# A change to a kernel

A Trainium2 kernel in raw Bass. Each change is traced through the code before it is run; then its result is given, and at the end why.

## The inputs

From the reference program:

~~~python
D_MODEL = 1024
BATCH = 1
SEQ = 512
DEPTH = 2
CHUNK = 64
N_MIXERS = 4
HEAD_DIM = 64
ROT_DIM = HEAD_DIM // 4
ROPE_THETA = 500000.0
NORM_EPS = 1e-6
QBLK = 128
NEG_INF = -1e30
A_HEADS = D_MODEL // HEAD_DIM
A_KV_HEADS = 4
WINDOW = 128
WIN_CHUNKS = WINDOW // CHUNK
B_HEADS = D_MODEL // (2 * HEAD_DIM)
C_HEADS = D_MODEL // HEAD_DIM
C_LOOKBACK = 8
MAX_REL = 256
D_HEADS = D_MODEL // HEAD_DIM
D_KV_HEADS = 4
IDX_HEADS = 8
IDX_DIM = 64
TOPK_MAX = 256
D_FF = 2816
CONV_W = 3
A_IN = (A_HEADS + 2 * A_KV_HEADS) * HEAD_DIM
B_IN = 3 * B_HEADS * 2 * HEAD_DIM
C_IN = 3 * C_HEADS * HEAD_DIM
D_IN = (D_HEADS + 2 * D_KV_HEADS) * HEAD_DIM + IDX_HEADS * IDX_DIM + IDX_DIM + IDX_HEADS
kernel_name = 'hybrid_chunk_causal_interleaved_trunk'
_drawn_inputs = setup_inputs
def setup_inputs(seed: int = 0) -> dict:
    key = jax.random.key(seed)
    ks = iter(jax.random.split(key, 32))
    f32 = jnp.float32
    def w(shape, fan_in):
        return jax.random.normal(next(ks), shape, f32) * fan_in ** -0.5
    def gain(shape):
        return 1.0 + 0.02 * jax.random.normal(next(ks), shape, f32)
    def small(shape, sc):
        return sc * jax.random.normal(next(ks), shape, f32)
    na, nb, nc, nd = (_n_layers_of(i) for i in range(N_MIXERS))
    x = jax.random.normal(next(ks), (BATCH, SEQ, D_MODEL), f32)
    offset = jax.random.randint(next(ks), (BATCH, 1), 0, 4096, dtype=jnp.int32)
    positions = (offset + jnp.arange(SEQ, dtype=jnp.int32)[None, :]).astype(jnp.int32)
    return {
        'x': x,
        'positions': positions,
        'attn_norm': gain((DEPTH, D_MODEL)),
        'ffn_norm': gain((DEPTH, D_MODEL)),
        'ffn_w_up': w((DEPTH, D_MODEL, 2 * D_FF), D_MODEL),
        'ffn_conv_w': w((DEPTH, CONV_W, D_FF), CONV_W),
        'ffn_conv_b': small((DEPTH, D_FF), 0.02),
        'ffn_w_down': w((DEPTH, D_FF, D_MODEL), D_FF),
        'a_w_in': w((na, D_MODEL, A_IN), D_MODEL),
        'a_sinks': small((na, A_HEADS), 0.5),
        'a_w_out': w((na, A_HEADS * HEAD_DIM, D_MODEL), A_HEADS * HEAD_DIM),
        'b_w_in': w((nb, D_MODEL, B_IN), D_MODEL),
        'b_lam_q1': small((nb, HEAD_DIM), 0.1),
        'b_lam_k1': small((nb, HEAD_DIM), 0.1),
        'b_lam_q2': small((nb, HEAD_DIM), 0.1),
        'b_lam_k2': small((nb, HEAD_DIM), 0.1),
        'b_subln': gain((nb, 2 * HEAD_DIM)),
        'b_w_out': w((nb, B_HEADS * 2 * HEAD_DIM, D_MODEL), B_HEADS * 2 * HEAD_DIM),
        'c_w_in': w((nc, D_MODEL, C_IN), D_MODEL),
        'c_rel_bias': small((nc, C_HEADS, 2 * MAX_REL + 1), 0.1),
        'c_w_out': w((nc, C_HEADS * HEAD_DIM, D_MODEL), C_HEADS * HEAD_DIM),
        'd_w_in': w((nd, D_MODEL, D_IN), D_MODEL),
        'd_idx_knorm': gain((nd, IDX_DIM)),
        'd_w_out': w((nd, D_HEADS * HEAD_DIM, D_MODEL), D_HEADS * HEAD_DIM),
        'final_norm': gain((D_MODEL,)),
    }
def setup_inputs(seed=0):
    import zlib
    import numpy as np
    out = dict(_drawn_inputs(seed))
    spreads = {}
    factors = {'attn_norm': 2.726,
     'ffn_conv_b': 3.625,
     'a_sinks': 64.0,
     'b_lam_q2': 190.151,
     'b_subln': 49.122,
     'final_norm': 23.215}
    for name, (base, spread) in spreads.items():
        noise = np.random.default_rng([zlib.crc32(name.encode()), seed]).standard_normal(out[name].shape)
        drawn = base * np.exp(spread * noise) if base else spread * noise
        out[name] = __import__('jax').numpy.asarray(drawn.astype(out[name].dtype))
    for name, factor in factors.items():
        out[name] = (out[name] * factor).astype(out[name].dtype)
    return out
~~~

## The kernel

This version passes the check below. Parts that the changes do not touch are left out, as marked.

~~~python
from contextlib import ExitStack
from itertools import chain
import math
import concourse.bass as bass
from concourse import mybir
P = 128
T = 512
NT = T // P
D = 1024
KC = D // P
HD = 64
UW = 384
# ... lines 13 to 15 left out
EPS = 1e-6
NEG = -1e30
SCALE = HD ** -0.5
# ... lines 19 to 29 left out
for _name, _n, _cols, _dmas, _cut in (
        ("attnA", UA, KC * UW, 3, 4), ("outA", OB, KC * ODC * P, 1, 4),
        ("up0", FB, KC * 2 * P, 2, 1), ("down0", FB, D, 1, 2),
        ("attnB", UB, KC * UW, 3, 4), ("outB", OB, KC * ODC * P, 1, 4),
        ("up1", FB, KC * 2 * P, 2, 1), ("down1", FB, D, 1, 2)):
# ... lines 35 to 40 left out
R_CONVW, R_CONVB, R_ATTN, R_FFN, R_SUBLN, R_ALL = 0, 66, 88, 96, 104, 105
# ... lines 42 to 49 left out
class Chain:
    def __init__(self, eng, sem):
        self.eng, self.sem, self.base, self.k = eng, sem, 0, 0
    def link(self, ins):
        ins.then_inc(self.sem, 1)
        self.k += 1
        self.eng.wait_ge(self.sem, self.base + self.k)
# ... lines 57 to 59 left out
    def enter(self, r, per, at=0):
        self.start, self.per = self.base + self.k - per * at, per
        self.base, self.k = r * per + self.start, 0
    def leave(self, turns):
        assert self.k == self.per, (self.k, self.per)
        self.base, self.k = self.start + self.per * turns, 0
def trunk(nc, x, positions, attn_norm, ffn_norm, ffn_w_up, ffn_conv_w, ffn_conv_b, ffn_w_down,
# ... lines 67 to 69 left out
    with ctx:
        def sb(name, shape, dt=F32, stack=ctx):
            return stack.enter_context(nc.sbuf_tensor(name, shape, dt))
        def sem(name):
            return ctx.enter_context(nc.semaphore(name))
# ... lines 75 to 80 left out
        y_ss, y_bias, y_rstd = nb[:, :, 0:2], sd[:, 0, :], sd[:, 1, :]
        h_hi = sb("h_hi", [P, KC, T], F32R)
        h_lo = sb("h_lo", [P, KC, T], F32R)
        w_hi = sb("w_hi", [P, 2, KC * UW], F32R)
        w_lo = sb("w_lo", [P, 2, KC * UW], F32R)
        xT = sb("xT", [P, KC, T])
        raw = sb("raw", [P, 2, KC * UW])
        htmp = sb("htmp", [P, 2, T])
        sq = sb("sq", [P, 2, T])
        rstd = sb("rstd", [P, T])
# ... lines 91 to 97 left out
        gain_end = htmp[:, :, :]
# ... lines 99 to 104 left out
        with ExitStack() as st:
            ot_hi = sb("ot_hi", [P, KC, T], F32R, st)
            ot_lo = sb("ot_lo", [P, KC, T], F32R, st)
            qk = sb("qk", [P, NT, UW], F32, st)
            qt_hi = sb("qt_hi", [P, 3, T], F32R, st)
            qt_lo = sb("qt_lo", [P, 3, T], F32R, st)
# ... lines 111 to 113 left out
            pt_hi = sb("pt_hi", [P, 2, T], F32R, st)
            pt_lo = sb("pt_lo", [P, 2, T], F32R, st)
        with ExitStack() as st:
            u_all = sb("u_all", [P, FB, T], F32, st)
            u_align = sb("u_align", [P, 64], F32, st)
            u_hi = sb("u_hi", [P, 2, T], F32R, st)
            u_lo = sb("u_lo", [P, 2, T], F32R, st)
            conv = sb("conv", [P, 2, T], F32, st)
            gated = sb("gated", [P, 2, T], F32, st)
            normed = sb("normed", [P, 2, T], F32, st)
            ssacc = sb("ssacc", [P, T], F32, st)
        with ExitStack() as st:
            x_tok = sb("x_tok", [P, NT, D], F32, st)
# ... lines 127 to 139 left out
        ps = ctx.enter_context(nc.psum_tensor("ps", [P, 8, T], F32))
# ... lines 141 to 154 left out
        ident_done = sem("ident_done")
        pos_done = sem("pos_done")
        posT_tr = sem("posT_tr")
        posT_done = sem("posT_done")
        ang_done = sem("ang_done")
        trig_done = sem("trig_done")
        vecT_tr = sem("vecT_tr")
        vecT_done = sem("vecT_done")
        lam_sum = sem("lam_sum")
        lam_exp = sem("lam_exp")
        x_tr0 = sem("x_tr0")
        x_ready0 = sem("x_ready0")
        hhi_done0 = sem("hhi_done0")
        hlo_done0 = sem("hlo_done0")
        x_tr = sem("x_tr")
        x_sq = sem("x_sq")
        x_ready = sem("x_ready")
        sq_done = sem("sq_done")
        ss_done = sem("ss_done")
        ms_done = sem("ms_done")
        ln_done = sem("ln_done")
        rstd_done = sem("rstd_done")
        hhi_done = sem("hhi_done")
        hlo_done = sem("hlo_done")
        proj_done = sem("proj_done")
        proj_out = sem("proj_out")
        rope_done = sem("rope_done")
        vlo_done = sem("vlo_done")
        vhi2_done = sem("vhi2_done")
        vlo2_done = sem("vlo2_done")
        tr_done = sem("tr_done")
        thi_done = sem("thi_done")
        tlo_done = sem("tlo_done")
        ptr_done = sem("ptr_done")
        phi_done = sem("phi_done")
        plo_done = sem("plo_done")
        s_done = sem("s_done")
        nb_done = sem("nb_done")
        exp_done = sem("exp_done")
        p_done = sem("p_done")
        pv_done = sem("pv_done")
        ohi_done = sem("ohi_done")
        olo_done = sem("olo_done")
        osq_done = sem("osq_done")
        oms_done = sem("oms_done")
        oln_done = sem("oln_done")
        orstd_done = sem("orstd_done")
        otmp_done = sem("otmp_done")
        oproj_done = sem("oproj_done")
        up_done = sem("up_done")
        conv_done = sem("conv_done")
        silu_done = sem("silu_done")
        u_done = sem("u_done")
        uhi_done = sem("uhi_done")
        ulo_done = sem("ulo_done")
        down_used = sem("down_used")
        down_done = sem("down_done")
        y_sq = sem("y_sq")
        y_based = sem("y_based")
# ... lines 214 to 219 stand in the diff
        stored = sem("stored")
        dve_self = sem("dve_self")
        def first_x(kc, t=None):
            if t is None:
                return ps[:, 4 + kc // 2, (kc % 2) * 2 * P:(kc % 2 + 1) * 2 * P]
            return ps[:, 4 + kc // 2, (kc % 2 * 2 + t % 2) * P:(kc % 2 * 2 + t % 2 + 1) * P]
        def pair_cols(pair):
            return slice(pair * 2 * P, (pair + 1) * 2 * P)
        def qk_bank(u, c):
            return (TB, 2, 3)[c] if isinstance(u, int) and u == 0 else TB
        def pj(u, t):
            return t if isinstance(u, int) and u == 0 else PJ[t % 2]
        def values(kind, dst, s, t, bank):
            src = ps[:, bank, 2 * P:UW]
            if kind == "B":
                return dst[:, s, t, :], src
            return (dst[:, s, t, :].rearrange("p (c d) -> p c d", c=2),
                    src[:, HD:].unsqueeze(1).broadcast_to((P, 2, HD)))
        def probs(kind, dst, t):
            if kind == "B":
                n = (t + 1) * P
                return dst[:, t % 2, 0:n], ps[:, s_bank(t), 0:n]
            return dst[:, 0, :], ps[:, s_bank(t), :]
        def outputs_a(dst, u, t, e):
            rows = slice(e * HD, (e + 1) * HD)
            src = ps[:, OBK, :].rearrange("p (j e c q) -> p e c j q", j=2, e=2, c=2)
            return (dst[rows, 2 * u:2 * u + 2, t * P:(t + 1) * P].rearrange("p c (j q) -> p c j q", j=2),
                    src[rows, e, :, :, :])
        def keys_of(tensor, rows, t, j):
            blocks = tensor[rows, 2, :].rearrange("p (b k) -> p b k", b=2 * NT)
            step = NT if j or t == 0 else NT - 1
            return blocks[:, t:t + step + 1:step, :]
        def keys_by_parity(ap):
            return ap.rearrange("p (par t k) -> p t par k", par=2, t=NT)
        def shifted(kept, tensor, u, half):
            rows = slice(half * HD, (half + 1) * HD)
            return (kept[rows, 1, 0:(NT - 1) * P].rearrange("p (t d) -> p t d", t=NT - 1),
                    tensor[rows, u % 2, 1 - half:NT - half, :])
        def head_queries(tensor):
            return tensor[:, 0:2, :].rearrange("p c t -> p (c t)").rearrange("p (g c q) -> p g c q", g=2 * NT, c=2)
        block = ctx.enter_context(nc.Block())
        def first(ph):
            return PHASES[ph][0]
        def n_blocks(ph):
            return PHASES[ph][1]
        def landed(ph, s, turn):
            return PHASES[ph][4] + 16 * PHASES[ph][3] * (turn + 1)
        def cols(ph):
            return PHASES[ph][2]
        def parts(ph):
            return PHASES[ph][5]
        def part_done(ph, i, c=None):
            n = parts(ph)
            return i * n + (PHASES[ph][6] + (n if c is None else c + 1))
        def turn_of(ph, i, c):
            return (c + 2) % 4 if ph == "attnB" and isinstance(i, int) and i == 0 else c
        UNIT0 = {"A": 0, "B": UA}
        QFILLS = {"A": 3, "B": 2}
        FILL0 = {"A": 0, "B": UA * 3}
# ... lines 279 to 284 left out
        def layer(ph):
            return 0 if first(ph) < first("attnB") else 1
        def wait_used(eng, ph, i):
# ... lines 288 to 294 left out
            elif isinstance(i, int) and i == FB - 1:
                eng.wait_ge(down_done, KC * (l + 1))
# ... lines 297 to 299 left out
        def _(sp):
            xv = x.rearrange("b (t p) d -> p (b t) d", p=P)
            for t in range(2):
                sp.dma_start(x_tok[:, t, :], xv[:, t, :]).then_inc(x_landed[t], 16)
            def load_attn(ph, s, i, chunks, signal):
# ... lines 305 to 307 left out
                sp.dma_start(rv[:, chunks, 0:qw], wv[:, chunks, bass.ds(i * qw, qw)]).then_inc(signal, 16)
                for side in range(2):
                    at = qw + side * kvw
                    sp.dma_start(rv[:, chunks, at:at + kvw],
                                 wv[:, chunks, bass.ds(i * kvw + (D if side == 0 else v_at(ph)), kvw)])\
                      .then_inc(signal, 16)
            def load(ph, s, turn, wait):
                i = 2 * turn + s
                if wait == "own":
                    sp.wait_ge(lo_done, part_done(ph, i - 2))
                elif wait == "before":
                    q = ORDER[ORDER.index(ph) - 1]
                    sp.wait_ge(lo_done, part_done(q, n_blocks(q) - 2 + s))
                if ph[:4] == "attn":
                    load_attn(ph, s, i, slice(0, KC), raw_landed[s])
                elif ph[:3] == "out":
                    w = a_w_out if ph == "outA" else b_w_out
                    wv = w[0].rearrange("(k p) n -> p k n", p=P)
                    rv = raw[:, s, 0:cols(ph)].rearrange("p (k n) -> p k n", k=KC)
                    sp.dma_start(rv, wv[:, :, bass.ds(i * ODC * P, ODC * P)])\
                      .then_inc(raw_landed[s], 16)
                elif ph[:2] == "up":
                    wv = ffn_w_up[int(ph[2])].rearrange("(k p) n -> p k n", p=P)
                    rv = raw[:, s, 0:cols(ph)].rearrange("p (k g n) -> p k g n", k=KC, g=2)
                    for g in range(2):
                        sp.dma_start(rv[:, :, g, :], wv[:, :, bass.ds(i * P + g * F, P)])\
                          .then_inc(raw_landed[s], 16)
                else:
                    wv = ffn_w_down[int(ph[4])].rearrange("(f p) n -> p f n", p=P)
                    sp.dma_start(raw[:, s, 0:D], wv[:, bass.ds(i, 1), :])\
                      .then_inc(raw_landed[s], 16)
            def v_at(ph):
                return D + 256 if ph == "attnA" else 2 * D
            def vectors(l):
                n = CONVW * FB
                sp.dma_start(vrow[R_CONVW:R_CONVW + n, l, :],
                             ffn_conv_w[l].rearrange("c (f p) -> (c f) p", p=P)).then_inc(vec_landed, 16)
                sp.dma_start(vrow[R_CONVB:R_CONVB + FB, l, :],
                             ffn_conv_b[l].rearrange("(f p) -> f p", p=P)).then_inc(vec_landed, 16)
                sp.dma_start(vrow[R_ATTN:R_ATTN + KC, l, :],
                             attn_norm[l].rearrange("(f p) -> f p", p=P)).then_inc(vec_landed, 16)
                sp.dma_start(vrow[R_FFN:R_FFN + KC, l, :],
                             ffn_norm[l].rearrange("(f p) -> f p", p=P)).then_inc(vec_landed, 16)
            load_attn("attnA", 0, 0, slice(0, KC // 2), half_landed)
            load_attn("attnA", 0, 0, slice(KC // 2, KC), raw_landed[0])
            for t in range(2, NT):
                sp.dma_start(x_tok[:, t, :], xv[:, t, :]).then_inc(x_landed[t], 16)
            load("attnA", 1, 0, None)
            vectors(0)
            vectors(1)
            sp.dma_start(vrow[R_SUBLN:R_SUBLN + 1, 1, :], b_subln).then_inc(vec_landed, 16)
            sp.dma_start(sink_in[:, :], a_sinks.partition_broadcast(P)).then_inc(sink_landed, 16)
            for i, v in enumerate((b_lam_q1, b_lam_k1, b_lam_q2, b_lam_k2)):
                sp.dma_start(lam[:, i, :], v.partition_broadcast(P)).then_inc(lam_landed, 16)
            for ph in ORDER:
                for s in range(2):
                    if ph != ORDER[0]:
                        load(ph, s, 0, "before")
                if ph == "up1":
                    sp.wait_ge(olo_done, NT * UA + UB)
                    sp.dma_start(gain_end.rearrange("p a b -> p (a b)"), final_norm.partition_broadcast(P))\
                      .then_inc(gain_end_landed, 16)
                if n_blocks(ph) == 4:
                    for s in range(2):
                        load(ph, s, 1, "own")
                else:
                    with sp.Fori(1, n_blocks(ph) // 2) as r:
                        for s in range(2):
                            load(ph, s, r, "own")
# ... lines 377 to 383 stand in the diff
        @block.gpsimd
        def _(pool):
            pool.memset(ident[:, :], 0.0).then_inc(const_done, 1)
            pool.wait_ge(const_done, 1)
            pool.affine_select(out=ident[:, :], in_=ident[:, :], compare_op=ALU.not_equal, fill=1.0,
                               base=0, pattern=[[-1, P]], channel_multiplier=1).then_inc(ident_done, 1)
            for i in range(HALF):
                pool.memset(invf[:, i:i + 1], inv_freq(i)).then_inc(const_done, 1)
            pool.memset(ones_d[:, :], 1.0 / D).then_inc(const_done, 1)
            pool.memset(eps[:, :], EPS).then_inc(const_done, 1)
            pool.memset(mask_q[:, :], 0.0).then_inc(const_done, 1)
            pool.memset(mask_k[:, :], 0.0).then_inc(const_done, 1)
            pool.wait_ge(const_done, 1 + HALF + 4)
            for row in (0, HD):
                pool.memset(mask_q[row:row + 1, 0:HD], 1.0).then_inc(const_done, 1)
                pool.memset(mask_q[row + 32:row + 33, HD:P], 1.0).then_inc(const_done, 1)
                pool.memset(mask_k[row:row + 1, 0:HD], NEG).then_inc(const_done, 1)
                pool.memset(mask_k[row:row + 1, 3 * HD:4 * HD], NEG).then_inc(const_done, 1)
                pool.memset(mask_k[row + 32:row + 33, 0:2 * HD], NEG).then_inc(const_done, 1)
            pool.wait_ge(const_done, CONSTS)
        @block.tensor
        def _(pe):
            def hi_lo(out_, a_hi, a_lo, b_hi, b_lo, start, stop):
                pe.matmul(out_, a_lo, b_hi, start=start, stop=False)
                pe.matmul(out_, a_hi, b_lo, start=False, stop=False)
                return pe.matmul(out_, a_hi, b_hi, start=False, stop=stop)
            pe.wait_ge(ident_done, 1)
            def keep_running(k):
                for _ in range(k):
                    pe.transpose(ps[:, 3, 0:P], ident[:, :], ident[:, :])
            keep_running(12)
            pe.wait_ge(pos_done, 1)
            pe.transpose(ps[:, 0, 0:NT], pos_f[:, :], ident[0:NT, 0:NT]).then_inc(posT_tr, 1)
            pe.wait_ge(gain_landed, 16)
            pe.transpose(ps[:, 1, 0:KC], grow[:, :], ident[0:KC, 0:KC]).then_inc(posT_tr, 1)
            for t in range(2):
                pe.wait_ge(x_landed[t], 16)
                for kc in range(KC):
                    ins = pe.transpose(first_x(kc, t), x_tok[:, t, kc * P:(kc + 1) * P], ident[:, :])
                    if t == 1:
                        ins.then_inc(x_tr0, 1)
            keep_running(32)
            pe.wait_ge(const_done, CONSTS)
            def little_vectors():
                pe.wait_ge(vec_landed, 16 * 9)
                pe.transpose(ps[:, TB, 0:R_SUBLN], vrow[0:R_SUBLN, 0, :], ident[0:R_SUBLN, 0:R_SUBLN])
                pe.transpose(ps[:, TB, P:P + R_ALL], vrow[0:R_ALL, 1, :],
                             ident[0:R_ALL, 0:R_ALL]).then_inc(vecT_tr, 1)
            def mean_square(norm):
                pe.wait_ge(ss_done, KC * norm)
                pe.matmul(ps[:, TB, :], ones_d[:, :], ssacc[:, :], start=True, stop=True)\
                  .then_inc(ms_done, 1)
            def mean_square_tok(norm):
                pe.wait_ge(ss_done, KC * norm)
                for t in range(NT):
                    ins = pe.matmul(ps[:, OBK, t:t + 1], ssacc[:, t * P:(t + 1) * P], ones_d[:, 0:1],
                                    start=True, stop=True)
                ins.then_inc(ms_done, 1)
            def projection(kind, u, s, tiles):
# ... lines 443 to 469 left out
            def first_pair():
# ... lines 471 to 473 left out
                for kc in range(KC):
# ... lines 475 to 483 left out
                    if kc >= FIRST_BACK:
                        for t in range(2, NT):
                            pe.wait_ge(x_landed[t], 16)
                        for k in (2 * (kc - FIRST_BACK), 2 * (kc - FIRST_BACK) + 1):
# ... lines 488 to 490 left out
                            for t in range(2, NT):
                                ins = pe.transpose(first_x(k, t), x_tok[:, t, k * P:(k + 1) * P], ident[:, :])
# ... lines 493 to 759 left out
            def down_pair(l, r, is_first, is_last):
# ... lines 761 to 768 left out
                for s, dc in order:
                    part = dc * parts(ph) // KC
                    if (s, part) not in begun:
# ... lines 772 to 774 left out
                        begun.add((s, part))
# ... lines 776 to 781 left out
                    if is_last and s == 1:
                        ins.then_inc(down_done, 1)
# ... lines 784 to 790 left out
            def down_tok_pair(r, is_first, is_last):
# ... lines 792 to 802 left out
                for s, t in order:
                    if s not in begun:
                        pe.wait_ge(lo_done, part_done(ph, r * 2 + s))
                        pe.wait_ge(ulo_done, r * 2 + (FB + s + 1))
                        begun.add(s)
# ... lines 808 to 811 left out
                    for h in range(2):
                        c = slice(h * T, (h + 1) * T)
                        ins = hi_lo(ps[:, 2 * t + h, :], u_hi[:, s, tok], u_lo[:, s, tok],
                                    w_hi[:, s, c], w_lo[:, s, c], start=False, stop=(is_last and s == 1))
                        if is_last and s == 1:
                            ins.then_inc(down_done, 1)
# ... lines 818 to 846 left out
        def _(act):
            def high(ph, s, turn, used=None, c=0, wait=None):
# ... lines 849 to 857 left out
                act.activation(w_hi[:, s, at], raw[:, s, at], ACT.Copy).then_inc(hi_done, 1)
# ... lines 859 to 866 left out
            def gained(norm, dc, gain):
                act.wait_ge(x_ready, KC * norm + dc + 1)
                act.activation(h_hi[:, dc, :], xT[:, dc, :], ACT.Copy, scale=gain).then_inc(hhi_done, 1)
# ... lines 870 to 873 left out
            def rsqrt(norm, dst, src, scale=1.0):
                if norm != NORM["A"]:
                    act.wait_ge(ms_done, norm)
                act.activation(dst, src, ACT.Ln, bias=eps[:, :], scale=scale).then_inc(ln_done, 1)
                act.wait_ge(ln_done, norm + 1)
                act.activation(dst, dst, ACT.Exp, scale=-0.5).then_inc(rstd_done, 1)
            def take(kind, u, s, t):
# ... lines 881 to 885 left out
                bank, scale = ps[:, b, :], rstd_tok[:, t:t + 1]
                if kind == "A":
                    act.activation(qk[:, t, 5 * HD:6 * HD], bank[:, 4 * HD:5 * HD], ACT.Copy, scale=scale)
                    act.activation(qk[:, t, 0:5 * HD], bank[:, 0:5 * HD], ACT.Copy, scale=scale)
                else:
                    act.activation(qk[:, t, 0:2 * P], bank[:, 0:2 * P], ACT.Copy, scale=scale)
                dst, src = values(kind, v_hi, s, t, b)
                act.activation(dst, src, ACT.Copy, scale=scale).then_inc(proj_out, 1)
            def high_qk(kind, u, c):
# ... lines 895 to 900 left out
                act.activation(dst, src, ACT.Copy).then_inc(thi_done, 1)
            def shift_v(u):
# ... lines 903 to 905 left out
                for half in range(2):
                    dst, src = shifted(pt_hi, v_hi, u, half)
                    act.activation(dst, src.bitcast(F32), ACT.Copy).then_inc(vhi2_done, 1)
            def high_p(kind, u, t):
                act.wait_ge(ptr_done, tile_no(kind, u, t))
                act.activation(*probs(kind, pt_hi, t), ACT.Copy).then_inc(phi_done, 1)
            def exps_a(u, t):
                act.wait_ge(nb_done, NT * u + t + 1)
                act.activation(es[:, t, :], sd[:, t, :], ACT.Exp)
                for e in range(2):
                    for j in range(2):
                        k = 2 * e + j
                        ins = act.activation(prob[:, t % 2, k * P:(k + 1) * P],
                                             ps[:, s_bank(t) + e, j * P:(j + 1) * P], ACT.Exp,
                                             bias=nb[:, t, k:k + 1], scale=SCALE,
                                             accum_out=rowsum[:, t, k:k + 1])
                ins.then_inc(exp_done, 1)
            def exps_b(u, t):
                n = (t + 1) * P
                act.wait_ge(nb_done, u * NT + (NT * UNIT0["B"] + t + 1))
                for e in range(2):
                    ins = act.activation(prob[:, t % 2, e * T:e * T + n], ps[:, s_bank(t) + e, 0:n],
                                         ACT.Exp, bias=nb[:, t, e:e + 1], scale=SCALE,
# ... lines 929 to 935 left out
            def trigonometry():
# ... lines 937 to 939 left out
                act.activation(sin16[:, :, 0:HALF], ang[:, :, :], ACT.Sin, scale=-1.0)
                act.activation(sin16[:, :, HALF:ROT], ang[:, :, :], ACT.Sin).then_inc(trig_done, 1)
            def square_tokens(t):
# ... lines 943 to 945 left out
                act.activation(sq[:, :, :].rearrange("p a b -> p (a b)"), x_tok[:, t, :], ACT.Square,
                               accum_out=x_ss[:, t:t + 1]).then_inc(x_sq, 1)
            def gained0(pair, kc):
                act.wait_ge(x_ready if pair else x_ready0, kc + 1)
                at = pair_cols(pair)
                act.activation(h_hi[:, kc, at], xT[:, kc, at], ACT.Copy,
                               scale=vecT[:, 0, R_ATTN + kc:R_ATTN + kc + 1])\
# ... lines 953 to 969 left out
            rsqrt(NORM["A"], rstd_tok[:, :], x_ss[:, :], 1.0 / D)
# ... lines 971 to 986 left out
            def high_out_a(u, t):
                act.wait_ge(pv_done, NT * u + t + 1)
                for e in range(2):
                    dst, src = outputs_a(ot_hi, u, t, e)
                    ins = act.activation(dst, src, ACT.Copy)
# ... lines 992 to 1042 left out
            def high_u(l, s, f):
                act.wait_ge(u_done, f + (FB * l + 1))
                act.activation(u_hi[:, s, :], u_all[:, bass.ds(f, 1), :], ACT.Copy).then_inc(uhi_done, 1)
# ... lines 1046 to 1082 left out
            def rsqrt_head(u):
                act.wait_ge(oms_done, u + 1)
                act.activation(rstd[:, :], ps[:, TB, :], ACT.Ln, bias=eps[:, :], scale=float(D // P))\
                   .then_inc(oln_done, 1)
                act.wait_ge(oln_done, u + 1)
                act.activation(rstd[:, :], rstd[:, :], ACT.Exp, scale=-0.5).then_inc(orstd_done, 1)
            def high_out_b(u):
                act.wait_ge(otmp_done, u + 1)
                act.activation(ot_hi[:, bass.ds(u, 1), :], htmp[:, 0, :], ACT.Copy).then_inc(ohi_done, 1)
            def unit_b(u, s, more=True, more2=True):
                before = not (isinstance(u, int) and u == 0)
                def weights(c):
                    if isinstance(u, int) and u == UB - 1:
                        return
                    if isinstance(u, int):
                        high_after("attnB", u, c)
                    else:
                        high("attnB", s, r + 1, ("attnB", u), c)
                high_p("B", u, 0)
                if before:
                    rsqrt_head(u - 1)
                exps_b(u, 1)
                if more:
                    take("B", u + 1, 1 - s, 1)
                if before:
                    high_out_b(u - 1)
                weights(0)
                weights(1)
                high_p("B", u, 1)
                if more:
                    take("B", u + 1, 1 - s, 2)
                weights(2)
                exps_b(u, 2)
                if more:
                    take("B", u + 1, 1 - s, 3)
                weights(3)
                if more:
                    high_qk("B", u + 1, 0)
                high_p("B", u, 2)
                exps_b(u, 3)
                if more:
                    high_qk("B", u + 1, 1)
                high_p("B", u, 3)
                if more:
                    exps_b(u + 1, 0)
                if isinstance(u, int) and u == UB - 2:
                    high_whole("attnB", UB - 1)
                act.wait_ge(pv_done, tile_no("B", u, NT - 1))
                act.activation(sq[:, 0, :], ps[:, OBK, :], ACT.Square).then_inc(osq_done, 1)
                if more2:
                    take("B", u + 2, s, 0)
            for t in range(NT):
                take("B", 0, 0, t)
            first_scores("B", exps_b)
            unit_b(0, 0)
            unit_b(1, 1)
            with act.Fori(1, UB // 2 - 1) as r:
                for s in range(2):
                    unit_b(r * 2 + s, s)
            unit_b(UB - 2, 0, more2=False)
            unit_b(UB - 1, 1, more=False, more2=False)
            rsqrt_head(UB - 1)
            high_out_b(UB - 1)
            after_out(1)
            feed_forward(1)
            for t in range(NT):
                for h in range(2):
                    act.wait_ge(down_done, KC + 2 * t + h + 1)
                    act.activation(sq[:, h, :], ps[:, 2 * t + h, :], ACT.Square,
                                   accum_out=y_ss[:, t, h:h + 1]).then_inc(y_sq, 1)
                act.wait_ge(y_sq, 2 * t + 2)
                act.wait_ge(y_based, t + 1)
                act.activation(y_rstd[:, t:t + 1], y_ss[:, t, 1:2], ACT.Ln, bias=y_bias[:, t:t + 1],
# ... lines 1156 to 1161 stand in the diff
            def low_w(ph, s, i, c=0):
                if c >= parts(ph):
                    return
                n = cols(ph) // parts(ph)
                at = slice(c * n, (c + 1) * n)
                dve.wait_ge(hi_done, part_done(ph, i, turn_of(ph, i, c)))
                dve.tensor_tensor(w_lo[:, s, at], raw[:, s, at], w_hi[:, s, at].bitcast(F32),
                                  ALU.subtract).then_inc(lo_done, 1)
            def low_after(ph, b, c=0):
                if b + 2 < n_blocks(ph):
                    low_w(ph, b % 2, b + 2, c)
                elif ph != ORDER[-1]:
                    low_w(ORDER[ORDER.index(ph) + 1], b % 2, b % 2, c)
            def low_whole(ph, b):
                for c in range(4):
                    low_after(ph, b, c)
            def add_squares(norm, dc):
                n = KC * (norm - 1) + dc
                dve.wait_ge(sq_done, n + 1)
                if dc == 0:
                    dve.tensor_copy(ssacc[:, :], sq[:, 0, :]).then_inc(ss_done, 1)
                    return
                if n:
                    dve.wait_ge(ss_done, n)
                dve.tensor_tensor(ssacc[:, :], ssacc[:, :], sq[:, dc % 2, :], ALU.add)\
                   .then_inc(ss_done, 1)
            def low_h(norm, kc, gain):
                dve.wait_ge(hhi_done, KC * norm + kc + 1)
                dve.scalar_tensor_tensor(out=h_lo[:, kc, :], in0=xT[:, kc, :], scalar=gain,
                                         in1=h_hi[:, kc, :].bitcast(F32), op0=ALU.mult,
                                         op1=ALU.subtract).then_inc(hlo_done, 1)
            def rope(kind, u):
                nh = 6 if kind == "A" else 4
                x_ = qk[:, :, 0:nh * HD].rearrange("p t (h d) -> p t h d", h=nh)
                c = cos16[:, :, :].unsqueeze(2)
                s = sin16[:, :, :].unsqueeze(2)
                a, b = ropeA[:, :, 0:nh, :], ropeB[:, :, 0:nh, :]
                lo, hi = slice(0, HALF), slice(HALF, ROT)
                dve.wait_ge(proj_out, u * NT + (NT * (UNIT0[kind] + 1)))
                own.mark(dve.tensor_tensor(a, x_[:, :, :, 0:ROT], c.broadcast_to((P, NT, nh, ROT)), ALU.mult))
                own.mark(dve.tensor_tensor(b[:, :, :, lo], x_[:, :, :, hi],
                                           s[:, :, :, lo].broadcast_to((P, NT, nh, HALF)), ALU.mult))
                own.link(dve.tensor_tensor(b[:, :, :, hi], x_[:, :, :, lo],
                                           s[:, :, :, hi].broadcast_to((P, NT, nh, HALF)), ALU.mult))
                dve.tensor_tensor(x_[:, :, :, 0:ROT], a, b, ALU.add).then_inc(rope_done, 1)
            def low_v(kind, u, s, t):
                dve.wait_ge(proj_out, u * NT + (NT * UNIT0[kind] + t + 1))
                b = pj(u, t)
                dst, src = values(kind, v_lo, s, t, b)
                dve.scalar_tensor_tensor(out=dst, in0=src, scalar=rstd_tok[:, t:t + 1],
                                         in1=values(kind, v_hi, s, t, b)[0].bitcast(F32), op0=ALU.mult,
                                         op1=ALU.subtract).then_inc(vlo_done, 1)
            def low_qk(kind, u, c):
                dve.wait_ge(thi_done, fill_no(kind, u, c))
                dst, src, hi = qt_lo[:, c, :], ps[:, qk_bank(u, c), :], qt_hi[:, c, :].bitcast(F32)
                if kind == "A" and c == 2:
                    dst, hi = keys_by_parity(dst), keys_by_parity(hi)
                    src = src.rearrange("p (t par k) -> p t par k", t=NT, par=2)
                elif kind == "A":
                    dst, hi = head_queries(qt_lo)[:, :, c, :], head_queries(qt_hi)[:, :, c, :].bitcast(F32)
# ... lines 1222 to 1235 left out
            def maxima_a(u, t):
# ... lines 1237 to 1241 left out
                own.link(dve.scalar_tensor_tensor(out=nb[:, t, :], in0=den[:, t, :], scalar=SCALE,
                                                  in1=sink, op0=ALU.mult, op1=ALU.min))
                dve.tensor_tensor(sd[:, t, :], nb[:, t, :], sink, ALU.subtract).then_inc(nb_done, 1)
            def divide_a(u, t):
                dve.wait_ge(exp_done, NT * u + t + 1)
                own.link(dve.tensor_tensor(den[:, t, :], rowsum[:, t, :], es[:, t, :], ALU.add))
                own.link(dve.reciprocal(rden[:, t, :], den[:, t, :]))
                p = prob[:, t % 2, 0:T].rearrange("p (h k) -> p h k", h=4)
                r = rden[:, t, :].unsqueeze(2).broadcast_to((P, 4, P))
                dve.tensor_tensor(p, p, r, ALU.mult).then_inc(p_done, 1)
            def maxima_b(u, t):
# ... lines 1253 to 1256 left out
                dve.tensor_scalar(nb[:, t, 0:2], den[:, t, 0:2], SCALE, None, ALU.mult)\
                   .then_inc(nb_done, 1)
            def combine_b(u, t):
# ... lines 1260 to 1262 left out
                own.link(dve.tensor_scalar(rden[:, t, 2:3], rden[:, t, 1:2], neglam[:, :], None, ALU.mult))
                p0, p1 = prob[:, t % 2, 0:n], prob[:, t % 2, T:T + n]
                own.link(dve.tensor_scalar(p1, p1, rden[:, t, 2:3], None, ALU.mult))
                dve.scalar_tensor_tensor(out=p0, in0=p0, scalar=rden[:, t, 0:1], in1=p1, op0=ALU.mult,
                                         op1=ALU.add).then_inc(p_done, 1)
# ... lines 1268 to 1274 left out
            def angles():
                dve.wait_ge(posT_done, 1)
                dve.wait_ge(const_done, 1 + HALF)
                own.link(dve.tensor_tensor(ang[:, :, :], posT[:, :].unsqueeze(2).broadcast_to((P, NT, HALF)),
                                           invf[:, :].unsqueeze(1).broadcast_to((P, NT, HALF)), ALU.mult))
                own.link(dve.tensor_scalar(turns[:, :, :], ang[:, :, :], 1.0 / (2 * math.pi), ROUND,
                                           ALU.mult, ALU.add))
                own.link(dve.tensor_scalar(turns[:, :, :], turns[:, :, :], ROUND, None, ALU.subtract))
                for part in TWO_PI_PARTS:
                    own.link(dve.scalar_tensor_tensor(out=ang[:, :, :], in0=turns[:, :, :], scalar=-part,
                                                      in1=ang[:, :, :], op0=ALU.mult, op1=ALU.add))
                own.link(dve.tensor_scalar(ang[:, :, :], ang[:, :, :], PI_BELOW, -PI_BELOW, ALU.min, ALU.max))
                own.link(dve.tensor_scalar(angneg[:, :, :], ang[:, :, :], -1.0, None, ALU.mult))
                own.link(dve.tensor_tensor(angneg[:, :, :], ang[:, :, :], angneg[:, :, :], ALU.max))
                dve.tensor_scalar(angcos[:, :, :], angneg[:, :, :], -1.0, math.pi / 2, ALU.mult, ALU.add)\
# ... lines 1290 to 1293 left out
            def low_h0(pair, kc):
                dve.wait_ge(hhi_done if pair else hhi_done0, kc + 1)
                at = pair_cols(pair)
                dve.scalar_tensor_tensor(out=h_lo[:, kc, at], in0=xT[:, kc, at],
                                         scalar=vecT[:, 0, R_ATTN + kc:R_ATTN + kc + 1],
                                         in1=h_hi[:, kc, at].bitcast(F32), op0=ALU.mult,
# ... lines 1300 to 1316 left out
            def little_vectors():
# ... lines 1318 to 1322 left out
                for c in range(2):
                    rows = slice(c * HD, (c + 1) * HD)
                    src = sink_in[rows, :].rearrange("p (u c e) -> p u c e", u=UA, c=2)[:, :, c, :]
                    own.link(dve.tensor_scalar(nsink[rows, :].rearrange("p (u e j) -> p u e j", u=UA, e=2),
                                               src.unsqueeze(3).broadcast_to((HD, UA, 2, 2)), -1.0, None,
                                               ALU.mult))
            def lambda_sums():
                dve.wait_ge(lam_landed, 64)
                for i in range(2):
                    ins = dve.tensor_tensor_reduce(lam[:, 2 * i, :], lam[:, 2 * i, :], lam[:, 2 * i + 1, :],
                                                   1.0, 0.0, ALU.mult, ALU.add, lam_s[:, i:i + 1])
# ... lines 1334 to 1336 left out
            def lambda_of_sums():
# ... lines 1338 to 1340 left out
                own.link(dve.tensor_scalar(gainB[:, :], vecT[:, 1, R_SUBLN:R_SUBLN + 1], 1.0 - LAMBDA_INIT,
                                           None, ALU.mult))
# ... lines 1343 to 1418 left out
            def add_to_stream(norm, done, n, banks, gain, weights):
                late = KC + 1 if norm == NORM["B"] else 2 if gain else 1
                for dc in range(KC + late):
                    if dc < KC:
                        dve.wait_ge(done, n + dc + 1)
                        dve.tensor_tensor(xT[:, dc, :], xT[:, dc, :], ps[:, banks[dc % len(banks)], :],
                                          ALU.add).then_inc(x_ready, 1)
# ... lines 1426 to 1441 left out
            def gate(l, s, f):
# ... lines 1443 to 1446 left out
                own.link(dve.tensor_tensor(a, ps[:, 2 * s, :], rstd[:, :], ALU.mult))
                own.link(dve.tensor_scalar(c, a, w(R_CONVW + 2 * FB), w(R_CONVB), ALU.mult, ALU.add))
                own.link(dve.scalar_tensor_tensor(out=c[:, 1:], in0=a[:, 0:T - 1], scalar=w(R_CONVW + FB),
                                                  in1=c[:, 1:], op0=ALU.mult, op1=ALU.add))
                dve.scalar_tensor_tensor(out=c[:, 2:], in0=a[:, 0:T - 2], scalar=w(R_CONVW),
                                         in1=c[:, 2:], op0=ALU.mult, op1=ALU.add).then_inc(conv_done, 1)
                dve.wait_ge(conv_done, f + (FB * l + 1))
                own.link(dve.tensor_tensor(a, ps[:, 2 * s + 1, :], rstd[:, :], ALU.mult))
                dve.wait_ge(silu_done, f + (FB * l + 1))
                dve.tensor_tensor(u_all[:, bass.ds(f, 1), :].rearrange("p a b -> p (a b)"), gated[:, s, :],
                                  a, ALU.mult).then_inc(u_done, 1)
            def feed_forward(l):
# ... lines 1459 to 1478 left out
                if l == 0:
                    add_to_stream(NORM["B"], down_done, 0, range(KC), (1, R_ATTN), weights)
# ... lines 1481 to 1483 left out
            def norm_head(u):
                dve.wait_ge(orstd_done, u + 1)
                dve.scalar_tensor_tensor(out=htmp[:, 0, :], in0=ps[:, OBK, :], scalar=gainB[:, :],
                                         in1=rstd[:, :], op0=ALU.mult, op1=ALU.mult).then_inc(otmp_done, 1)
# ... lines 1488 to 1491 left out
                                  ALU.subtract).then_inc(olo_done, 1)
            def unit_b(u, s, more=True, more2=True):
                before = not (isinstance(u, int) and u == 0)
                def weights(c):
                    if isinstance(u, int) and u == UB - 1:
                        return
                    if isinstance(u, int):
                        low_after("attnB", u, c)
                    else:
                        low_w("attnB", s, u + 2, c)
                low_p("B", u, 0)
                if before:
                    norm_head(u - 1)
                combine_b(u, 1)
                if more:
                    low_v("B", u + 1, 1 - s, 1)
                if before:
                    low_out_b(u - 1)
                weights(0)
                maxima_b(u, 2)
                low_p("B", u, 1)
                weights(1)
                if more:
                    low_v("B", u + 1, 1 - s, 2)
                weights(2)
                combine_b(u, 2)
                if more:
                    low_v("B", u + 1, 1 - s, 3)
                    rope("B", u + 1)
                maxima_b(u, 3)
                if more:
                    low_qk("B", u + 1, 0)
                weights(3)
                low_p("B", u, 2)
                if more:
                    low_qk("B", u + 1, 1)
                combine_b(u, 3)
                if more:
                    maxima_b(u + 1, 0)
                low_p("B", u, 3)
                if more:
                    combine_b(u + 1, 0)
                    maxima_b(u + 1, 1)
                if isinstance(u, int) and u == UB - 2:
                    low_whole("attnB", UB - 1)
                if more2:
                    low_v("B", u + 2, s, 0)
            first_scores("B", maxima_b, combine_b)
            unit_b(0, 0)
            unit_b(1, 1)
            with dve.Fori(1, UB // 2 - 1) as r:
                own.enter(r, PER_UNIT_B * 2, 1)
                for s in range(2):
                    unit_b(r * 2 + s, s)
            own.leave(UB // 2 - 1)
            unit_b(UB - 2, 0, more2=False)
            unit_b(UB - 1, 1, more=False, more2=False)
            norm_head(UB - 1)
            low_out_b(UB - 1)
            after_out(1)
            feed_forward(1)
            def base(t):
                dve.wait_ge(y_sq, 2 * t + 1)
                dve.tensor_scalar(y_bias[:, t:t + 1], y_ss[:, t, 0:1], 1.0 / D, EPS, ALU.mult, ALU.add)\
                   .then_inc(y_based, 1)
# ... lines 1557 to 1569 stand in the diff
_INS = ["x", "positions", "attn_norm", "ffn_norm", "ffn_w_up", "ffn_conv_w", "ffn_conv_b", "ffn_w_down",
        "a_w_in", "a_sinks", "a_w_out", "b_w_in", "b_lam_q1", "b_lam_k1", "b_lam_q2", "b_lam_k2",
        "b_subln", "b_w_out", "final_norm"]
def kernel(**inputs):
    import numpy as _np
    import concourse.bacc as _bacc
    from concourse import mybir as _mybir
    from concourse.bass_utils import run_bass_kernel_spmd as _run
    nc = _bacc.Bacc("TRN2", target_bir_lowering=False, num_devices=1)
    arrays, args = {}, []
    for name in _INS:
        a = _np.ascontiguousarray(inputs[name])
        arrays[f"in_{name}"] = a
        args.append(nc.dram_tensor(f"in_{name}", a.shape, _mybir.dt.from_np(a.dtype),
                                   kind="ExternalInput").ap())
    args.append(nc.dram_tensor("out_0", (1, T, D), _mybir.dt.float32, kind="ExternalOutput").ap())
    trunk(nc, *args)
    r = _run(nc, [arrays], core_ids=[0])
    return r.results[0]["out_0"]
~~~

## The check

Each version is built for the chip and then run in the instruction-level simulator with its race detector on. The run must end, and the outputs must be finite and agree with the reference within bounds. A version can fail by a data race, a semaphore race, a deadlock, NaN or inf, wrong values, a read of memory that it has not written, or a refusal by the build. The simulator fills memory that was never written with NaN and refuses most reads of bytes that still belong to an earlier tile.

## Change 1, to the kernel above

~~~diff
--- before.py
+++ after.py
@@ -214,6 +214,8 @@
         y_ln = sem("y_ln")
         y_root = sem("y_root")
         y_out = sem("y_out")
+        y_gained = sem("y_gained")
+        y_out_act = sem("y_out_act")
         gain_end_landed = sem("gain_end_landed")
         gain_landed = sem("gain_landed")
         half_landed = sem("half_landed")
@@ -377,7 +379,10 @@
             ov = out.rearrange("b (t p) d -> p (b t) d", p=P)
             half = D // 2
             for b in range(2 * NT):
-                sp.wait_ge(y_out, b + 1)
+                if b == 2 * NT - 2:
+                    sp.wait_ge(y_out_act, 1)
+                else:
+                    sp.wait_ge(y_out, min(b + 1, 2 * NT - 1))
                 at = slice(b % 2 * half, (b % 2 + 1) * half)
                 sp.dma_start(ov[:, b // 2, at], x_tok[:, b // 2, at]).then_inc(stored, 16)
             sp.wait_ge(stored, 16 * 2 * NT)
@@ -1156,6 +1161,10 @@
                                scale=1.0 / D).then_inc(y_ln, 1)
                 act.wait_ge(y_ln, t + 1)
                 act.activation(y_rstd[:, t:t + 1], y_rstd[:, t:t + 1], ACT.Exp, scale=-0.5).then_inc(y_root, 1)
+            act.wait_ge(y_root, NT)
+            act.wait_ge(y_gained, 1)
+            act.activation(x_tok[:, NT - 1, 0:T], x_tok[:, NT - 1, 0:T], ACT.Copy,
+                           scale=y_rstd[:, NT - 1:NT]).then_inc(y_out_act, 1)
         @block.vector
         def _(dve):
             own = Chain(dve, dve_self)
@@ -1557,13 +1566,18 @@
             dve.wait_ge(gain_end_landed, 16)
             base(0)
             for t in range(NT):
+                if t == NT - 2:
+                    dve.wait_ge(down_done, KC + 2 * (NT - 1) + 1)
+                    dve.tensor_tensor(x_tok[:, NT - 1, 0:T], ps[:, 2 * NT - 2, :], gain_end[:, 0, :],
+                                      ALU.mult).then_inc(y_gained, 1)
                 dve.wait_ge(y_root, t + 1)
                 for h in range(2):
-                    dve.scalar_tensor_tensor(out=x_tok[:, t, h * T:(h + 1) * T], in0=ps[:, 2 * t + h, :],
-                                             scalar=y_rstd[:, t:t + 1], in1=gain_end[:, h, :], op0=ALU.mult,
-                                             op1=ALU.mult).then_inc(y_out, 1)
-                if t + 1 < NT:
-                    base(t + 1)
+                    if not (t == NT - 1 and h == 0):
+                        dve.scalar_tensor_tensor(out=x_tok[:, t, h * T:(h + 1) * T], in0=ps[:, 2 * t + h, :],
+                                                 scalar=y_rstd[:, t:t + 1], in1=gain_end[:, h, :], op0=ALU.mult,
+                                                 op1=ALU.mult).then_inc(y_out, 1)
+                    if t + 1 < NT and h == 0:
+                        base(t + 1)
 def inv_freq(i):
     import numpy as np
     return float(np.power(np.float32(THETA), np.float32(-2.0 * i / ROT), dtype=np.float32))
~~~

### Trace

1. Hunks in order.
 - Semaphores `y_gained` and `y_out_act` are added.
 - The SP store loop waits on `y_out_act` for b = 6. For the others it waits on `y_out` capped at 7.
 - ACT gets a tail after its loop: waits on `y_root` and `y_gained`, then an in-place Copy with scale on `x_tok[:, 3, 0:512]`, which increments `y_out_act`.
 - DVE at t = 2 gets a wait on `down_done` and a `tensor_tensor` from PSUM bank 6 times `gain_end[:, 0, :]` into `x_tok[:, 3, 0:512]`.
 - The DVE product for (t = 3, h = 0) is dropped, and `base(t + 1)` moves between h = 0 and h = 1.

2. Constants: T = 512, NT = 4, KC = 8, D = 1024. `x_tok[:, 3, 0:T]` is [128, 512], `ps[:, 2 * NT - 2, :]` is bank 6 with 512 fp32, and `gain_end[:, 0, :]` is [128, 512]. All three shapes agree. The new DVE instruction takes one input from PSUM and one from SBUF, so it keeps the one-PSUM-input limit. The ACT Copy uses a [128, 1] scale from `y_rstd`, an ordinary per-partition scale.

3. Do the store counts close? `y_out` rises by 2 at each of t = 0, 1, 2 and by 1 at t = 3, for a total of 7. SP waits for 1 to 6 at b = 0..5, for `y_out_act` 1 at b = 6, and for min(8, 7) = 7 at b = 7. The seventh increment belongs to (t = 3, h = 1), which is columns 512:1024 of tile 3, exactly what b = 7 stores. `stored` still totals 16 * 8. The counts of `y_out` and `y_out_act` each come from one engine in queue order. This closes.

4. Does the moved `base` still work? `base(t + 1)` waits `y_sq >= 2t + 3`. ACT supplies that after its Exp for t, which increments `y_root` to t + 1, a value DVE has already waited for. At t = 0, `base(1)` waits `y_sq` 3, which needs only `down_done` KC + 3. At t = 2, `base(3)` waits for 7, supplied by the bank 6 square. ACT's wait `y_based, t + 1` is met by those bases. No cycle arises.

5. Can the new `dve.wait_ge(down_done, KC + 2 * (NT - 1) + 1)` block for ever? The threshold is 8 + 7 = 15. `down_done` carries KC = 8 from layer 0, and `down_tok_pair` adds one per (t, h) for s = 1 of the last pair, ending at 16. DVE has finished `feed_forward(1)` before this point, so the last pair's low halves precede the wait on its queue. PE needs nothing later from DVE. The order list is left out, but ACT's own wait `KC + 2 * t + h + 1` before reading bank `2 * t + h` pairs 15 with bank 6. Bank 6 is complete when DVE reads it, and PE's remaining work is in bank 7.

6. Who else owns the bytes of `x_tok[:, 3, 0:512]`? `x_tok` starts its own stack, as `u_all` does, so the range at byte 12288 corresponds to `u_all` block 6. ACT's `high_u` read of block 6 is followed by the `uhi_done` increment, the low half and the last matmuls, all before `down_done` reaches 15. DVE's own accesses come before it by the same chain. No earlier reader remains.

7. Is the ACT tail ordered? The data comes from the DVE product, whose completion raises `y_gained`; ACT waits for 1. `y_rstd[:, 3:4]` comes from ACT's fourth Exp, whose increment takes `y_root` to 4; ACT waits for NT. The read and write coincide in one elementwise instruction. SP reads only after `y_out_act`. The product order changes from (p * rstd) * gain to (p * gain) * rstd, a rounding difference. `gain_end` is guarded by the `gain_end_landed` wait before the loop. All close.

8. Does anything order the DVE read of bank 6 with ACT's read of bank 6? ACT at t = 3, h = 0 runs:
 `act.wait_ge(down_done, KC + 2 * t + h + 1)` with value 15, then `act.activation(sq[:, h, :], ps[:, 2 * t + h, :], ACT.Square, ...)` on bank 6.
 DVE waits for the same 15, then reads `ps[:, 2 * NT - 2, :]`. The shared predecessor is PE; neither wait names the other engine's bank 6 access.

9. Trying an order ACT first: before the new read, DVE's last wait that depends on ACT is `base(2)` at t = 1, h = 0, which asks `y_sq >= 5`. That covers ACT's squares only up to bank 4's. The wait for `y_root` 3 comes after the new read, and even it precedes ACT's bank 6 square. `base(3)`, which waits for `y_sq` 7, comes later still.

10. Trying DVE first: ACT reaches the bank 6 square after `y_based >= 3`, raised by `base(2)`, which DVE issues before the new product. ACT waits for `y_gained` only after its whole loop. So nothing holds ACT's square until the DVE product is done.

11. Can they meet in time? After `base(2)`, DVE does the (1, 1) product of 512 elements and then the new one. ACT, released by bank 5's square and `base(2)`, does a small Ln and Exp and then the bank 6 square. The spans are comparable, so overlap is plausible, not certain. In the earlier version DVE touched bank 6 only after `y_root` 4, which follows ACT's squares of both banks 6 and 7; the early read is what loses that order.

12. Does read against read matter? Both cover all 128 partitions, hence every quadrant of bank 6. The Trainium skill's PSUM page says two different engines on one bank and quadrant at the same time raise `PSUM_COLLISION`, ScalarE read with VectorE read included, and that colliding readers mostly get wrong data. The hardware does not arbitrate. So this is a bank conflict, though both accesses are reads. The Trainium skill does not say whether the simulator's detector reports read pairs.

13. Other banks: DVE's products at t use banks 2t and 2t + 1, after ACT has squared both by `y_root` t + 1, while ACT goes on to higher banks. Bank 7 is read by DVE only after `y_root` 4. These are ordered.

14. Weighing: counts, deadlock, aliasing, operands and values close. The one fault found is the unordered pair of bank 6 reads by ACT and DVE. Forecast: a PSUM bank conflict reported as a data race. The remaining chance of passing is that read pairs are not reported.

Verdict before the run: it fails with a data race (chance of passing: 35 in 100).

### Result

The version failed with a data race.

~~~text
PsumBankConflict: PSUM bank conflict (core 0): Activation READ(ps) and the earlier DVE READ(ps) both use PSUM bank 6, partitions 0-31, and nothing orders them: the earlier instruction is DVE instruction #1173 and engine Activation is only synchronized with DVE instructions through #1171.
Prior Instruction I-7093 : DVE TensorTensor wait:S[down_done]>=15 out=[dt.float32@x_tok_set+3072:[[4096, 128], [1, 512]]] in=[dt.float32@ps_set+3072:[[4096, 128], [1, 512]], dt.float32@htmp_set:[[1024, 128], [1, 512]]] op=AluOpType.mult  update:S[y_gained]++1
Current Instruction I-5207 : ACT Activation wait:S[down_done]>=15 out=[dt.float32@sq_set:[[1024, 128], [1, 512]], dt.float32@nb_set+12:[[16, 128], [1, 1]]] in=[dt.float32@ps_set+3072:[[4096, 128], [1, 512]], 0, 1, 0] func=ActivationFunctionType.Square  update:S[y_sq]++1
~~~

## Trying a fix

Steps 8 to 12 found it: I-7093, the DVE product (#1173), and I-5207, the ACT Square, both wait only for `down_done` 15 and read bank 6; Activation is synchronized through #1171. The product must follow that Square, which `base(3)` already secures with `y_sq` 7.

~~~diff
--- before.py
+++ after.py
@@ -1567,8 +1567,4 @@
             base(0)
             for t in range(NT):
-                if t == NT - 2:
-                    dve.wait_ge(down_done, KC + 2 * (NT - 1) + 1)
-                    dve.tensor_tensor(x_tok[:, NT - 1, 0:T], ps[:, 2 * NT - 2, :], gain_end[:, 0, :],
-                                      ALU.mult).then_inc(y_gained, 1)
                 dve.wait_ge(y_root, t + 1)
                 for h in range(2):
@@ -1579,4 +1575,7 @@
                     if t + 1 < NT and h == 0:
                         base(t + 1)
+                        if t == NT - 2:
+                            dve.tensor_tensor(x_tok[:, NT - 1, 0:T], ps[:, 2 * NT - 2, :], gain_end[:, 0, :],
+                                              ALU.mult).then_inc(y_gained, 1)
 def inv_freq(i):
     import numpy as np
~~~

The seventh `y_sq` increment belongs to the bank 6 Square, itself behind `down_done` 15, so the moved product follows both the matmuls and that read. ACT needs only `y_based` 3 to reach it, so no cycle arises. `y_gained` still rises once and `y_out` still ends at 7. ACT goes on to bank 7 only. The remaining risk is a hidden second fault in the new ACT tail. Chance of passing: 92 in 100.

The patched version passed the check.

The run confirms that the moved product is ordered after ACT's Square; the patched version was not run on a chip. The patch cures the fault. "The product must follow that Square" is too strong: either order would do. The product can no longer run before the Square, the wait for `y_root` 3 or the (2, 0) product, so that overlap is given up. It can still run beside ACT's bank 7 Square. Its own `down_done` wait is gone, and ACT's wait covers it.

## Why change 1 failed

The deciding rule is in the Trainium skill's PSUM page: two engines may not use one bank and quadrant at once, reads included. Before the change, `y_root` 4 put DVE's bank 6 read after ACT's squares. On a chip, overlap raises `PSUM_COLLISION` and mostly corrupts readers, so harm is possible; whether these two overlap on silicon is not run.

The trace in hindsight. The forecast was right, and steps 8 to 10 decided it.

The result settles step 12's doubt: the checker does report two reads of one bank. It also needs only missing order, so step 11's question of whether the spans meet in time did not matter to the check. Step 5's claim that PE has only bank 7 left rests partly on the left-out `order` list, supported by ACT's printed waits. The trace named no second fault, and the run of the patched version showed none.

To carry over. When a PSUM access on ScalarE or VectorE is added or moved, find a wait that orders it, in either direction, with every read or write that another engine makes in the same bank and quadrant; a shared wait on the TensorE result orders neither against the other.
